# Extra waits on semaphores from the start of a block, placed ahead of selected GpSimd, TensorE and Sync instructions in the decode and back blocks

A Trainium2 kernel in raw Bass, reviewed for correctness before it was run.

## The reference

~~~python
import jax, jax.numpy as jnp
from jax import lax
import numpy as np
D_MODEL = 1024
BATCH = 1
SEQ = 256
DEPTH = 1
DEC_BATCH = 8
DEC_SEQ = 8
PAST_LEN = 2048
PAGE_SIZE = 128
HEAD_DIM = 64
H_A = 8
W_A = H_A * HEAD_DIM
MOBA_BLOCK = 256
MOBA_TOPK = 3
H_B = 8
KV_B = 2
GROUP_B = H_B // KV_B
W_B = H_B * HEAD_DIM
W_KVB = KV_B * HEAD_DIM
CMP_LEN = 32
CMP_STRIDE = 16
CMP_HID = 256
SEL_BLOCK = 64
SEL_TOPN = 16
SEL_LOCAL = 2
WINDOW = 512
D_FF = -(-8 * D_MODEL // (3 * 256)) * 256
Q_CHUNK = 128
N_ADA = 6
EPS = 1e-6
NEG_INF = -1e30
FORCE_SCORE = 1e9
_SPLIT_SIZES = (W_A, W_A, W_A, W_B) + (W_KVB,) * 6 + (H_B * 3, D_MODEL, D_MODEL)
SPLIT_AT = tuple(int(v) for v in np.cumsum(_SPLIT_SIZES)[:-1])
IN_WIDTH = int(sum(_SPLIT_SIZES))
kernel_name = 'moba_nsa_gated_parallel_decoder_step'
def _rmsnorm(x, g):
    xf = x.astype(jnp.float32)
    y = xf * lax.rsqrt(jnp.mean(xf * xf, axis=-1, keepdims=True) + EPS)
    return (y * g.astype(jnp.float32)).astype(x.dtype)
def _alibi_slopes(n):
    return jnp.exp2(-8.0 * (jnp.arange(n, dtype=jnp.float32) + 1.0) / n)
def _masked_softmax(s, mask, axis):
    s = jnp.where(mask, s, NEG_INF)
    e = jnp.where(mask, jnp.exp(s - jnp.max(s, axis=axis, keepdims=True)), 0.0)
    return e / jnp.maximum(jnp.sum(e, axis=axis, keepdims=True), 1e-30)
def _gathered_block_attn(q, k, v, idx, ok, offset, block, slopes):
    B, T, KV, G, Dh = q.shape
    L = k.shape[1]
    nb = -(-L // block)
    pad = ((0, 0), (0, nb * block - L), (0, 0), (0, 0))
    kb = jnp.pad(k, pad).reshape(B, nb, block, KV, Dh).transpose(0, 1, 3, 2, 4)
    vb = jnp.pad(v, pad).reshape(B, nb, block, KV, Dh).transpose(0, 1, 3, 2, 4)
    n = idx.shape[-1]
    qc = min(Q_CHUNK, T)
    nc = T // qc
    kv_ar = jnp.arange(KV)[None, :, None]
    inner = jnp.arange(block)
    scale = Dh ** -0.5
    def one(args):
        q_c, i_c, ok_c, b, p0 = args
        ks = kb[b, i_c, kv_ar]
        vs = vb[b, i_c, kv_ar]
        qpos = (p0 + jnp.arange(qc))[:, None, None, None]
        kpos = i_c[..., None] * block + inner
        s = jnp.einsum('qkgd,qknsd->qkgns', q_c.astype(jnp.float32), ks.astype(jnp.float32)) * scale
        s = s - slopes[None, :, :, None, None] * (qpos - kpos).astype(jnp.float32)[:, :, None]
        mask = (ok_c[..., None] & (kpos <= qpos))[:, :, None]
        p = _masked_softmax(s, mask, (-2, -1))
        return jnp.einsum('qkgns,qknsd->qkgd', p, vs.astype(jnp.float32)).astype(q_c.dtype)
    step = jnp.arange(B * nc)
    xs = (q.reshape(B * nc, qc, KV, G, Dh), idx.reshape(B * nc, qc, KV, n),
          ok.reshape(B * nc, qc, KV, n), step // nc, offset + (step % nc) * qc)
    return lax.map(one, xs).reshape(B, T, KV, G, Dh)
def _moba(q, k, v, offset, slopes):
    B, T, H = q.shape[:3]
    L = k.shape[1]
    nb = -(-L // MOBA_BLOCK)
    kp = jnp.pad(k, ((0, 0), (0, nb * MOBA_BLOCK - L), (0, 0), (0, 0)))
    kmean = jnp.mean(kp.reshape(B, nb, MOBA_BLOCK, H, HEAD_DIM).astype(jnp.float32), axis=2)
    own = ((offset + jnp.arange(T)) // MOBA_BLOCK)[None, :, None, None]
    gate = jnp.einsum('bthd,bnhd->bthn', q[:, :, :, 0].astype(jnp.float32), kmean)
    gate = jnp.where(jnp.arange(nb) < own, gate, NEG_INF)
    _, top = lax.top_k(gate, min(MOBA_TOPK, nb))
    idx = jnp.concatenate([top, jnp.broadcast_to(own, (B, T, H, 1))], axis=-1)
    ok = jnp.concatenate([top < own, jnp.ones((B, T, H, 1), bool)], axis=-1)
    return _gathered_block_attn(q, k, v, idx, ok, offset, MOBA_BLOCK, slopes.reshape(H, 1))
def _compress(k, pe, w1, b1, w2, b2):
    B, L, KV, Dh = k.shape
    r = CMP_LEN // CMP_STRIDE
    nseg = -(-L // CMP_STRIDE)
    kp = jnp.pad(k, ((0, 0), (0, nseg * CMP_STRIDE - L), (0, 0), (0, 0)))
    seg = kp.reshape(B, nseg, CMP_STRIDE, KV, Dh)
    n_cmp = nseg - r + 1
    blk = jnp.concatenate([seg[:, j:j + n_cmp] for j in range(r)], axis=2)
    blk = blk + pe[:, None, :]
    flat = jnp.swapaxes(blk, 2, 3).reshape(B, n_cmp, KV, CMP_LEN * Dh)
    return jax.nn.gelu(flat @ w1 + b1) @ w2 + b2
def _nsa_cmp_sel(q, k_cmp, v_cmp, k_sel, v_sel, offset, w, slopes):
    B, T = q.shape[:2]
    L = k_cmp.shape[1]
    qpos = offset + jnp.arange(T)
    ck = _compress(k_cmp, w['cmp_pe'][0], w['cmp_w1'][0], w['cmp_b1'][0], w['cmp_w2'][0], w['cmp_b2'][0])
    cv = _compress(v_cmp, w['cmp_pe'][1], w['cmp_w1'][1], w['cmp_b1'][1], w['cmp_w2'][1], w['cmp_b2'][1])
    n_cmp = ck.shape[1]
    c_end = jnp.arange(n_cmp) * CMP_STRIDE + (CMP_LEN - 1)
    s = jnp.einsum('btkgd,bnkd->btkgn', q.astype(jnp.float32), ck.astype(jnp.float32)) * HEAD_DIM ** -0.5
    p_cmp = _masked_softmax(s, (c_end[None, :] <= qpos[:, None])[None, :, None, None, :], -1)
    o_cmp = jnp.einsum('btkgn,bnkd->btkgd', p_cmp, cv.astype(jnp.float32)).astype(q.dtype)
    nsb = -(-L // SEL_BLOCK)
    c_start = jnp.arange(n_cmp)[:, None] * CMP_STRIDE
    s_start = jnp.arange(nsb)[None, :] * SEL_BLOCK
    overlap = ((c_start < s_start + SEL_BLOCK) & (c_start + CMP_LEN > s_start)).astype(jnp.float32)
    imp = jnp.einsum('btkgn,nj->btkj', p_cmp, overlap)
    cur = (qpos // SEL_BLOCK)[None, :, None, None]
    jr = jnp.arange(nsb)
    forced = (jr == 0) | ((jr <= cur) & (jr > cur - SEL_LOCAL))
    imp = jnp.where(jr <= cur, jnp.where(forced, FORCE_SCORE, imp), NEG_INF)
    _, idx = lax.top_k(imp, min(SEL_TOPN, nsb))
    o_sel = _gathered_block_attn(q, k_sel, v_sel, idx, idx <= cur, offset, SEL_BLOCK,
                                 slopes.reshape(KV_B, GROUP_B))
    return o_cmp, o_sel
def _window_attn(q, k, v, qpos, kpos, slopes):
    s = jnp.einsum('btkgd,bskd->btkgs', q.astype(jnp.float32), k.astype(jnp.float32)) * HEAD_DIM ** -0.5
    dist = (qpos[:, None] - kpos[None, :]).astype(jnp.float32)
    s = s - slopes[None, None, :, :, None] * dist[None, :, None, None, :]
    mask = (kpos[None, :] <= qpos[:, None]) & (kpos[None, :] > qpos[:, None] - WINDOW) & (kpos[None, :] >= 0)
    p = _masked_softmax(s, mask[None, :, None, None, :], -1)
    return jnp.einsum('btkgs,bskd->btkgd', p, v.astype(jnp.float32)).astype(q.dtype)
def _window_banded(q, k, v, slopes):
    B, T = q.shape[:2]
    qc = min(Q_CHUNK, T)
    nc = T // qc
    pad = ((0, 0), (WINDOW, 0), (0, 0), (0, 0))
    kp = jnp.pad(k, pad)
    vp = jnp.pad(v, pad)
    def one(c):
        t0 = c * qc
        q_c = lax.dynamic_slice_in_dim(q, t0, qc, axis=1)
        k_c = lax.dynamic_slice_in_dim(kp, t0, WINDOW + qc, axis=1)
        v_c = lax.dynamic_slice_in_dim(vp, t0, WINDOW + qc, axis=1)
        return _window_attn(q_c, k_c, v_c, t0 + jnp.arange(qc), t0 - WINDOW + jnp.arange(WINDOW + qc), slopes)
    o = lax.map(one, jnp.arange(nc))
    return jnp.moveaxis(o, 0, 1).reshape(q.shape)
def _layer_inputs(x, c, w):
    B, T, _ = x.shape
    mod = jax.nn.silu(c) @ w['w_ada'] + w['b_ada']
    shift1, scale1, gate1, shift2, scale2, gate2 = jnp.split(mod[:, None, :], N_ADA, axis=-1)
    u = _rmsnorm(x, w['g_attn']) * (1.0 + scale1) + shift1
    qa, ka, va, qb, kc, vc, ks, vs, kw, vw, gn, ga, gb = jnp.split(u @ w['w_in'], SPLIT_AT, axis=-1)
    kvh = lambda t: t.reshape(B, T, KV_B, HEAD_DIM)
    m = {
        'q_a': qa.reshape(B, T, H_A, 1, HEAD_DIM),
        'k_a': ka.reshape(B, T, H_A, HEAD_DIM),
        'v_a': va.reshape(B, T, H_A, HEAD_DIM),
        'q_b': qb.reshape(B, T, KV_B, GROUP_B, HEAD_DIM),
        'k_cmp': kvh(kc), 'v_cmp': kvh(vc),
        'k_sel': kvh(ks), 'v_sel': kvh(vs),
        'k_win': kvh(kw), 'v_win': kvh(vw),
        'g_nsa': jax.nn.sigmoid(gn).reshape(B, T, KV_B, GROUP_B, 3),
        'g_a': jax.nn.sigmoid(ga),
        'g_b': jax.nn.sigmoid(gb),
    }
    return m, (gate1, shift2, scale2, gate2)
def _layer_output(x, o_a, o_cmp, o_sel, o_win, m, ada, w):
    B, T, _ = x.shape
    gate1, shift2, scale2, gate2 = ada
    g = m['g_nsa']
    o_b = g[..., 0:1] * o_cmp + g[..., 1:2] * o_sel + g[..., 2:3] * o_win
    y_a = o_a.reshape(B, T, W_A) @ w['w_pa']
    y_b = o_b.reshape(B, T, W_B) @ w['w_pb']
    mixed = (m['g_a'] * y_a + m['g_b'] * y_b) @ w['w_out']
    x = x + gate1 * mixed
    h = _rmsnorm(x, w['g_ffn']) * (1.0 + scale2) + shift2
    a, b = jnp.split(h @ w['w_gu'], 2, axis=-1)
    return x + gate2 * ((jax.nn.silu(a) * b) @ w['w_down'])
def _prompt_layer(x, c, w, slopes_a, slopes_b):
    B, T, _ = x.shape
    m, ada = _layer_inputs(x, c, w)
    o_a = _moba(m['q_a'], m['k_a'], m['v_a'], 0, slopes_a)
    o_cmp, o_sel = _nsa_cmp_sel(m['q_b'], m['k_cmp'], m['v_cmp'], m['k_sel'], m['v_sel'], 0, w, slopes_b)
    o_win = _window_banded(m['q_b'], m['k_win'], m['v_win'], slopes_b.reshape(KV_B, GROUP_B))
    y = _layer_output(x, o_a, o_cmp, o_sel, o_win, m, ada, w)
    moba_kv = jnp.stack([m['k_a'], m['v_a']], axis=2)
    nsa_kv = jnp.stack([m['k_cmp'], m['v_cmp'], m['k_sel'], m['v_sel']], axis=2)
    keep = min(WINDOW, T)
    nsa_win = jnp.stack([m['k_win'], m['v_win']], axis=2)[:, T - keep:]
    return y, moba_kv, nsa_kv, nsa_win
def _past_rows(cache, page_table, slot):
    rows = cache[page_table, :, slot]
    DB, n_pages, page = rows.shape[:3]
    return rows.reshape(DB, n_pages * page, rows.shape[3], rows.shape[4])
def _sample_layer(x, c, cache_moba_kv, cache_nsa_kv, cache_nsa_win, page_table, w, slopes_a, slopes_b):
    DB, T, _ = x.shape
    past = page_table.shape[1] * cache_moba_kv.shape[1]
    n_buf = cache_nsa_win.shape[1]
    m, ada = _layer_inputs(x, c, w)
    full = lambda cache, slot, new: jnp.concatenate([_past_rows(cache, page_table, slot), new], axis=1)
    o_a = _moba(m['q_a'], full(cache_moba_kv, 0, m['k_a']), full(cache_moba_kv, 1, m['v_a']), past, slopes_a)
    o_cmp, o_sel = _nsa_cmp_sel(m['q_b'], full(cache_nsa_kv, 0, m['k_cmp']), full(cache_nsa_kv, 1, m['v_cmp']),
                                full(cache_nsa_kv, 2, m['k_sel']), full(cache_nsa_kv, 3, m['v_sel']),
                                past, w, slopes_b)
    win_all = jnp.concatenate([cache_nsa_win, jnp.stack([m['k_win'], m['v_win']], axis=2)], axis=1)
    o_win = _window_attn(m['q_b'], win_all[:, :, 0], win_all[:, :, 1], past + jnp.arange(T),
                         past - n_buf + jnp.arange(n_buf + T), slopes_b.reshape(KV_B, GROUP_B))
    y = _layer_output(x, o_a, o_cmp, o_sel, o_win, m, ada, w)
    moba_kv = jnp.stack([m['k_a'], m['v_a']], axis=2)
    nsa_kv = jnp.stack([m['k_cmp'], m['v_cmp'], m['k_sel'], m['v_sel']], axis=2)
    return y, moba_kv, nsa_kv, win_all[:, T:]
def setup_inputs(seed: int = 0) -> dict:
    key = jax.random.key(seed)
    ks = jax.random.split(key, 24)
    n_pages = PAST_LEN // PAGE_SIZE
    n_pool = 5 * DEC_BATCH * n_pages // 4
    n_buf = min(WINDOW, PAST_LEN)
    def nrm(k, shape, scale):
        return jax.random.normal(k, shape, jnp.float32) * scale
    page_table = jax.random.permutation(ks[0], n_pool)[:DEC_BATCH * n_pages].reshape(DEC_BATCH, n_pages).astype(jnp.int32)
    return {
        'x_prompt': nrm(ks[1], (BATCH, SEQ, D_MODEL), 1.0),
        'x_sample': nrm(ks[2], (DEC_BATCH, DEC_SEQ, D_MODEL), 1.0),
        'cache_moba_kv': nrm(ks[3], (n_pool, PAGE_SIZE, 2, H_A, HEAD_DIM), 1.0),
        'cache_nsa_kv': nrm(ks[4], (n_pool, PAGE_SIZE, 4, KV_B, HEAD_DIM), 1.0),
        'cache_nsa_win': nrm(ks[5], (DEC_BATCH, n_buf, 2, KV_B, HEAD_DIM), 1.0),
        'page_table': page_table,
        'c_prompt': nrm(ks[6], (BATCH, D_MODEL), 1.0),
        'c_sample': nrm(ks[7], (DEC_BATCH, D_MODEL), 1.0),
        'w_ada': nrm(ks[8], (D_MODEL, N_ADA * D_MODEL), 0.5 * D_MODEL ** -0.5),
        'b_ada': nrm(ks[9], (N_ADA * D_MODEL,), 0.02),
        'g_attn': 1.0 + nrm(ks[10], (D_MODEL,), 0.02),
        'w_in': nrm(ks[11], (D_MODEL, IN_WIDTH), D_MODEL ** -0.5),
        'cmp_pe': nrm(ks[12], (2, CMP_LEN, HEAD_DIM), 0.1),
        'cmp_w1': nrm(ks[13], (2, CMP_LEN * HEAD_DIM, CMP_HID), (CMP_LEN * HEAD_DIM) ** -0.5),
        'cmp_b1': nrm(ks[14], (2, CMP_HID), 0.02),
        'cmp_w2': nrm(ks[15], (2, CMP_HID, HEAD_DIM), CMP_HID ** -0.5),
        'cmp_b2': nrm(ks[16], (2, HEAD_DIM), 0.02),
        'w_pa': nrm(ks[17], (W_A, D_MODEL), W_A ** -0.5),
        'w_pb': nrm(ks[18], (W_B, D_MODEL), W_B ** -0.5),
        'w_out': nrm(ks[19], (D_MODEL, D_MODEL), D_MODEL ** -0.5),
        'g_ffn': 1.0 + nrm(ks[20], (D_MODEL,), 0.02),
        'w_gu': nrm(ks[21], (D_MODEL, 2 * D_FF), D_MODEL ** -0.5),
        'w_down': nrm(ks[22], (D_FF, D_MODEL), D_FF ** -0.5),
        'g_final': 1.0 + nrm(ks[23], (D_MODEL,), 0.02),
    }
def reference(x_prompt, x_sample, cache_moba_kv, cache_nsa_kv, cache_nsa_win, page_table, c_prompt, c_sample,
              w_ada, b_ada, g_attn, w_in, cmp_pe, cmp_w1, cmp_b1, cmp_w2, cmp_b2, w_pa, w_pb, w_out,
              g_ffn, w_gu, w_down, g_final):
    w = {'w_ada': w_ada, 'b_ada': b_ada, 'g_attn': g_attn, 'w_in': w_in, 'cmp_pe': cmp_pe,
         'cmp_w1': cmp_w1, 'cmp_b1': cmp_b1, 'cmp_w2': cmp_w2, 'cmp_b2': cmp_b2, 'w_pa': w_pa,
         'w_pb': w_pb, 'w_out': w_out, 'g_ffn': g_ffn, 'w_gu': w_gu, 'w_down': w_down}
    slopes_a = _alibi_slopes(H_A)
    slopes_b = _alibi_slopes(H_B)
    xp, xs = x_prompt, x_sample
    for _ in range(DEPTH):
        xp, moba_kv_prompt, nsa_kv_prompt, nsa_win_prompt = _prompt_layer(xp, c_prompt, w, slopes_a, slopes_b)
        xs, moba_kv_sample, nsa_kv_sample, nsa_win_sample = _sample_layer(
            xs, c_sample, cache_moba_kv, cache_nsa_kv, cache_nsa_win, page_table, w, slopes_a, slopes_b)
    y_prompt = _rmsnorm(xp, g_final)
    y_sample = _rmsnorm(xs, g_final)
    return (y_prompt, y_sample, moba_kv_prompt, nsa_kv_prompt, nsa_win_prompt,
            moba_kv_sample, nsa_kv_sample, nsa_win_sample)
_drawn_inputs = setup_inputs
def setup_inputs(seed=0):
    import zlib
    import numpy as np
    out = dict(_drawn_inputs(seed))
    spreads = {}
    factors = {'cache_nsa_kv': 2.994,
     'g_attn': 3.007,
     'cmp_pe': 8.0,
     'cmp_b1': 8.0,
     'cmp_b2': 8.0,
     'g_ffn': 8.0,
     'g_final': 2.914}
    for name, (base, spread) in spreads.items():
        noise = np.random.default_rng([zlib.crc32(name.encode()), seed]).standard_normal(out[name].shape)
        drawn = base * np.exp(spread * noise) if base else spread * noise
        out[name] = __import__('jax').numpy.asarray(drawn.astype(out[name].dtype))
    for name, factor in factors.items():
        out[name] = (out[name] * factor).astype(out[name].dtype)
    return out
~~~

## The kernel before

This version passed the check below.

Parts that the change does not touch are left out, as marked.

~~~python
from contextlib import ExitStack
import concourse.bass as bass
from concourse import mybir
F32 = mybir.dt.float32
I32 = mybir.dt.int32
U32 = mybir.dt.uint32
ALU = mybir.AluOpType
ACT = mybir.ActivationFunctionType
AX = mybir.AxisListType
P = 128
D = 1024
KT = D // P
SEQ = 256
NB = 8
T = 8
NS = NB * T
TOK = SEQ + NS
PAST = 2048
PAGE = 128
DH = 64
H = 8
KV = 2
G = H // KV
SEG = 16
NSEG = PAST // SEG
NCMP = NSEG - 1
PSEG = SEQ // SEG
PCMP = PSEG - 1
MB = 256
NMB = PAST // MB
MTOP = 3
SB = 64
NSB = PAST // SB
CAND = NSB - 2
STOP = 16 - 3
WIN = 512
FF = 2816
FT = FF // P
NADA = 6
EPS = 1e-6
NEG = -1e30
SCALE = DH ** -0.5
QA, KA, VA, QB, KC, GN, GA, GB = 0, 512, 1024, 1536, 2048, 2816, 2840, 3864
RKA, RVA, RKC, RKS, RVS, RKW, RVW, ROWW = 0, 512, 1024, 1280, 1408, 1536, 1664, 1792
SLOTS = 4
SLABW = 2048
V_ADA, V_GA, V_GF, V_GZ, V_B1, V_PE, V_B2, NVEC = 0, 48, 56, 64, 72, 76, 108, 109
C_GSUM, C_BDEC, C_BOWN, C_BWIN, C_TIE, C_TIE8 = 0, 64, 64 + PAST, 64 + PAST + 512, 64 + PAST + 1024, 64 + PAST + 1024 + CAND * CAND
C64W = C_TIE8 + 64
C_BP0, C_BP1, C_MADD, C_MMUL, CPW = 0, 1024, 3072, 3104, 3136
T_TILES = [(0, 128), (128, 128), (256, 64)]
class Steps:
    def __init__(self, eng, sem, base=0):
        self.eng, self.sem, self.base, self.n = eng, sem, base, 0
    def do(self, ins):
        self.n += 1
        ins.then_inc(self.sem, 1)
        self.eng.wait_ge(self.sem, self.base + self.n)
def front_block(nc, sem, t, d, ps):
    loaded, x_loaded, c_loaded = sem("f_loaded"), sem("f_x_loaded"), sem("f_c_loaded")
    slab_landed = [sem(f"f_slab_landed{s}") for s in range(SLOTS)]
    slab_used = [sem(f"f_slab_used{s}") for s in range(SLOTS)]
    silu_done, x_tr, vec_tr, c_tr = sem("f_silu"), sem("f_x_tr"), sem("f_vec_tr"), sem("f_c_tr")
    xT_dve, xT_act, vecT_done, cT_done = sem("f_xT_dve"), sem("f_xT_act"), sem("f_vecT"), sem("f_cT")
    ada_mm, mod_done, sq_done, ss_mm, root_done = sem("f_ada_mm"), sem("f_mod"), sem("f_sq"), sem("f_ss_mm"), sem("f_root")
    u_done, q_mm, q_dve, q_act = sem("f_u"), sem("f_q_mm"), sem("f_q_dve"), sem("f_q_act")
    row_mm, row_dve, row_act = sem("f_row_mm"), sem("f_row_dve"), sem("f_row_act")
    kt_tr, kt_dve, kt_act = sem("f_kt_tr"), sem("f_kt_dve"), sem("f_kt_act")
    dve_step, stored, spilled = sem("f_dve_step"), sem("f_stored"), sem("f_spilled")
    u_pre = sem("f_u_pre")
    slab, xn, cn, vecn = t["slab"], t["xn"], t["cn"], t["vecn"]
    xT, uT, sq, cT, vecT, mod = t["xT"], t["uT"], t["sq"], t["cT"], t["vecT"], t["mod"]
    ident, ones = t["ident"], t["ones"]
    rows_p, rows_s = t["rows_p"], t["rows_s"]
    NROWJ = 21
    def w_slab(w, c0, n):
        return w[:, c0:c0 + n] if isinstance(c0, int) else w[:, bass.ds(c0, n)]
    with nc.Block() as block:
        @block.sync
        def _(sp):
            sp.dma_start(ident[:, :], d["c_ident"]).then_inc(c_loaded, 16)
            sp.dma_start(cn[0:1, :], d["c_prompt"]).then_inc(c_loaded, 16)
            sp.dma_start(cn[1:1 + NB, :], d["c_sample"]).then_inc(c_loaded, 16)
            w_ada = d["w_ada"].rearrange("(k p) n -> p k n", p=P)
            with sp.Fori(0, NADA) as it:
                for s in range(SLOTS):
                    sp.wait_ge(slab_used[s], it)
                    sp.dma_start(slab[:, s, :].rearrange("p (k n) -> p k n", k=KT),
                                 w_ada[:, :, bass.ds(it * D + 256 * s, 256)]).then_inc(slab_landed[s], 16)
            w_in = d["w_in"].rearrange("(k p) n -> p k n", p=P)
            for j in range(11):
                s = j % SLOTS
                sp.wait_ge(slab_used[s], NADA + j // SLOTS)
                if j in (2, 3):
                    for n, (g, kv) in enumerate([(g, kv) for g in range(2) for kv in range(KV)]):
                        c0 = QB + kv * 256 + (2 * (j - 2) + g) * DH
                        sp.dma_start(slab[:, s, :].rearrange("p (k n) -> p k n", k=KT)[:, :, n * DH:n * DH + DH],
                                     w_in[:, :, c0:c0 + DH]).then_inc(slab_landed[s], 16)
                else:
                    c0 = [QA, QA + 256, 0, 0, KA, KA + 256, VA, VA + 256, KC, KC + 256, KC + 512][j]
                    sp.dma_start(slab[:, s, :].rearrange("p (k n) -> p k n", k=KT),
                                 w_in[:, :, c0:c0 + 256]).then_inc(slab_landed[s], 16)
            sp.wait_ge(u_done, 3 * KT + 1)
            sp.dma_start(d["spill_x"], xT[:, :, :].rearrange("p k n -> p (k n)")).then_inc(spilled, 16)
# ... lines 105 to 138 left out
        def _(pe):
# ... lines 140 to 145 left out
            with pe.Fori(0, NADA) as it:
                for s in range(SLOTS):
                    pe.wait_ge(slab_landed[s], it * 16 + 16)
                    for ct in range(2):
                        out = ps[6][:, bass.ds(it * 72 + (2 * s + ct) * 9, 9)]
# ... lines 151 to 168 left out
            for m in range(8):
                s, ct = m // 2, m % 2
                if ct == 0:
                    pe.wait_ge(slab_landed[s], 16 * NADA + (16 if s < 2 else 64))
                if m >= 2:
                    pe.wait_ge(q_dve if m % 2 == 0 else q_act, m - 1 if m % 2 else m)
# ... lines 175 to 181 left out
            for j in range(4, 11):
                s = j % SLOTS
                pe.wait_ge(slab_landed[s], 16 * (NADA + j // SLOTS + 1) + (48 if s in (2, 3) else 0))
                for i, (t0, n) in enumerate(T_TILES):
                    r = 3 * (j - 4) + i
# ... lines 187 to 302 left out
UNITS = [(br, qt) for br in (0, 2, 3) for qt in range(2)]
BR_MOBA, BR_CMP, BR_SEL, BR_WIN = range(4)
# ... lines 305 to 308 left out
def prompt_block(nc, sem, t, d, ps):
# ... lines 310 to 323 left out
    NU = len(UNITS)
# ... lines 325 to 586 left out
GROUPS = ([("moba", lq, hp) for lq in range(4) for hp in range(4)]
          + [grp for q in range(4) for grp in (("cmp", q, 0), ("cmp", q, 1), ("sel", q, 0))] + [("win", 0, 0)])
NG = len(GROUPS)
SCORED = [g for g in range(NG) if GROUPS[g][0] != "cmp"]
NM = len(SCORED)
EVEN, ODD = (NG + 1) // 2, NG // 2
N_SCORE = 9
N_RING, N_SMALL, N_OUT = 13, 4, 3
DVE_STEPS = 20
E_MOBA, E_WIN, E_CMP, E_SEL = range(4)
# ... lines 597 to 599 left out
def decode_block(nc, sem, t, d, ps):
    k_landed = [sem(f"d_k{s}") for s in range(8)]
    v_landed = [sem(f"d_v{s}") for s in range(8)]
    nsa_landed = [sem(f"d_nsa{s}") for s in range(2)]
    win_landed, table_landed, index_ready, staged_index = (sem("d_win"), sem("d_table"), sem("d_index"),
                                                                     sem("d_staged_index"))
    q_zeroed, q_staged, relaid, kept = sem("d_q_zeroed"), sem("d_q_staged"), sem("d_relaid"), sem("d_kept")
    tr, copied_dve, copied_act, scored, scores_taken = (sem("d_tr"), sem("d_copied_dve"), sem("d_copied_act"),
                                                        sem("d_scored"), sem("d_scores_taken"))
    ring_mm, ring_taken, small_mm, small_taken = sem("d_ring_mm"), sem("d_ring_taken"), sem("d_small_mm"), sem("d_small_taken")
    out_mm, out_taken, v_used = sem("d_out_mm"), sem("d_out_taken"), sem("d_v_used")
    max_done, exp_done, pc_ready, dve_step = sem("d_max"), sem("d_exp"), sem("d_pc"), sem("d_dve_step")
# ... lines 612 to 614 left out
    hid, ckT, cv, wkv, qa, qb = t["hid"], t["ckT"], t["cv"], t["wkv"], t["qa_cur"], t["qb_cur"]
    c64, ident, rows, oT = t["c64"], t["ident"], t["rows_s"], t["oT_s"]
    ident64 = ident[0:64, 0:64]
    OWN = PAST
    with nc.Block() as block:
        @block.sync
        def _(sp):
            table = d["page_table"].rearrange("b g -> g b")
            for s in range(PAGE // SEG):
                sp.dma_start(t["table"][s:P:PAGE // SEG, :], table, allow_slow_non_contiguous=True).then_inc(table_landed, 16)
            sp.dma_start(t["seg_col"][:, :], d["c_seg"]).then_inc(table_landed, 16)
            with sp.Fori(0, NB) as it:
                sp.wait_ge(out_mm, it * N_OUT)
                sp.dma_start(wkv[:, :, :].rearrange("p c x -> p (c x)"),
                             d["cache_nsa_win"].rearrange("b (p c) x -> p b (c x)", c=4)[:, bass.ds(it, 1), :]
                             .rearrange("p b x -> p (b x)")).then_inc(win_landed, 16)
        @block.gpsimd
        def _(pool):
            def gather(dst, src, which, offset, landed):
                pool.indirect_dma_start(out=dst, out_offset=None, in_=src,
                                        in_offset=bass.IndirectOffsetOnAxis(ap=t["index_now"][:, which:which + 1], axis=0),
                                        element_offset=offset).then_inc(landed, 16)
            def gather_k(lq, which):
                for l in range(4 * lq, 4 * lq + 4):
                    gather(Kr[:, l % 8, :], d["cache_moba_kv"], which, l * 1024, k_landed[l % 8])
            def gather_v(lq, which):
                for l in range(4 * lq, 4 * lq + 4):
                    gather(Vr[:, l % 8, :], d["cache_moba_kv"], which, l * 1024 + 512, v_landed[l % 8])
            def gather_nsa(q, which):
                gather(nsa[:, q % 2, :], d["cache_nsa_kv"], which, q * 2048, nsa_landed[q % 2])
            def stage_index(which, column):
                pool.tensor_copy(t["index_now"][:, which:which + 1], t["index"][:, column]).then_inc(staged_index, 1)
            def relay_quarter(it, q):
                pool.wait_ge(nsa_landed[q % 2], it * 32 + 16 * (q // 2 + 1))
                pool.wait_ge(tr, it * NG + (16 + 3 * (q - 1) + 2 if q else 0))
                src = nsa[:, q % 2, :].rearrange("p (a b x) -> p a b x", a=2, b=2)
                for a in range(2):
                    pool.tensor_copy(relay[:, a, :].rearrange("p (c b e) -> p c b e", c=4, b=2),
                                     src[:, a, :, 0:256].rearrange("p b (c e) -> p c b e", c=4)).then_inc(relaid, 1)
                pool.tensor_copy(vsel[:, 4 * q:4 * q + 4, :],
                                 nsa[:, q % 2, :].rearrange("p (l x) -> p l x", l=4)[:, :, 384:512]).then_inc(kept, 1)
            def sequence(it, odd, more):
                gather_after(tr, it * NG + 4, gather_k, 2, odd)
                gather_after(tr, it * NG + 8, gather_k, 3, odd)
                relay_quarter(it, 0)
                if more:
                    pool.wait_ge(v_used, it * 4)
                    stage_index(1 - odd, bass.ds(it + 1, 1))
                    pool.wait_ge(staged_index, it + 2)
                    gather_after(tr, it * NG + 12, gather_k, 0, 1 - odd)
                    gather_after(tr, it * NG + 16, gather_k, 1, 1 - odd)
                for q in range(4):
                    if q:
                        relay_quarter(it, q)
                    pool.wait_ge(kept, it * 4 + q + 1)
                    pool.wait_ge(relaid, it * 8 + 2 * q + 2)
                    if q < 2:
                        gather_after(tr, it * NG + 16 + 3 * (q + 1), gather_nsa, q + 2, odd)
                    elif more:
                        gather_after(tr, it * NG + 16 + 3 * (q + 1), gather_nsa, q - 2, 1 - odd)
                gather_after(v_used, it * 4 + 1, gather_v, 2, odd)
                gather_after(v_used, it * 4 + 2, gather_v, 3, odd)
                if more:
                    gather_after(v_used, it * 4 + 3, gather_v, 0, 1 - odd)
                    gather_after(v_used, it * 4 + 4, gather_v, 1, 1 - odd)
            def gather_after(used, count, gather_quarter, q, which):
                pool.wait_ge(used, count)
                gather_quarter(q, which)
            pool.memset(qa[:, :], 0.0).then_inc(q_zeroed, 1)
            pool.memset(qb[:, :], 0.0).then_inc(q_zeroed, 1)
            pool.wait_ge(index_ready, 1)
            stage_index(0, slice(0, 1))
            pool.wait_ge(staged_index, 1)
            gather_k(0, 0)
            gather_k(1, 0)
            gather_nsa(0, 0)
            gather_nsa(1, 0)
            gather_v(0, 0)
            gather_v(1, 0)
            with pool.Fori(0, NB - 2, 2) as it:
                sequence(it, 0, True)
                sequence(it + 1, 1, True)
            sequence(NB - 2, 0, True)
            sequence(NB - 1, 1, False)
        @block.tensor
        def _(pe):
            def transposes(it, g):
                kind, q, i = GROUPS[g]
                if g % 2 == 0:
                    pe.wait_ge(copied_dve, it * EVEN + g // 2)
                else:
                    pe.wait_ge(copied_act, it * ODD + g // 2)
                if kind == "moba":
                    for l in range(4 * q, 4 * q + 4):
                        if i == 0:
                            pe.wait_ge(k_landed[l % 8], it * 32 + 16 * (l // 8 + 1))
                    srcs = [Kr[:, l % 8, P * i:P * i + P] for l in range(4 * q, 4 * q + 4)]
                elif kind == "cmp":
                    pe.wait_ge(relaid, it * 8 + 2 * q + i + 1)
                    srcs = [relay[:, i, P * c:P * c + P] for c in range(4)]
                elif kind == "sel":
                    pe.wait_ge(nsa_landed[q % 2], it * 32 + 16 * (q // 2 + 1))
                    srcs = [nsa[:, q % 2, 512 * l + 256:512 * l + 384] for l in range(4)]
                else:
                    pe.wait_ge(win_landed, it * 16 + 16)
                    srcs = [wkv[:, c, 0:P] for c in range(4)]
                for n, src in enumerate(srcs):
                    last = pe.transpose(ps[g % 2][:, P * n:P * n + P], src, ident[:, :])
                last.then_inc(tr, 1)
            def score(it, g):
                kind, q, i = GROUPS[g]
                s, m = bank_of_scores(g), SCORED.index(g)
                if g % 2 == 0:
                    pe.wait_ge(copied_dve, it * EVEN + g // 2 + 1)
                else:
                    pe.wait_ge(copied_act, it * ODD + g // 2 + 1)
                if i == 0:
                    pe.wait_ge(scores_taken, it * N_SCORE + max(s - 1, 0))
                lhsT = qa[:, 64 * i:64 * i + 64] if kind == "moba" else qb[:, :]
                pe.matmul(ps[2 + s % 2][0:64, :], lhsT, KTr[:, m % 4, :], start=i == 0,
                          stop=kind != "moba" or i == 3).then_inc(scored, 1)
            def ring_bank(it, r):
                pe.wait_ge(ring_taken, it * N_RING + max(r - 1, 0))
                return ps[4 + r % 2]
            def prob_transposes(it, S, r):
                for n in range(2):
                    bank = ring_bank(it, r + n)
                    for i in range(8):
                        c0 = P * (8 * n + i)
                        last = pe.transpose(bank[:, 64 * i:64 * i + 64], S[:, c0:c0 + P], ident64)
                    last.then_inc(ring_mm, 1)
                pe.transpose(ring_bank(it, r + 2)[0:64, 0:64], S[:, OWN:OWN + 64], ident64).then_inc(ring_mm, 1)
            def sequence(it):
                pe.wait_ge(q_staged, it * 4 + 4)
                pe.wait_ge(small_taken, it * N_SMALL)
                for hp in range(4):
                    pe.matmul(ps[7][0:64, 0:64], qa[:, 64 * hp:64 * hp + 64], t["kaT_s"][:, hp, :],
                              start=hp == 0, stop=hp == 3)
                pe.matmul(ps[7][0:64, 64:128], qb[:, :], t["ksT_s"][:, :], start=True, stop=True)
                pe.matmul(ps[7][0:64, 128:192], qb[:, :], t["kwT_s"][:, :], start=True, stop=True).then_inc(small_mm, 1)
                for g in range(NG):
                    transposes(it, g)
                    if g >= 2 and g - 2 in SCORED:
                        score(it, g - 2)
                score(it, NG - 2)
                score(it, NG - 1)
                pe.wait_ge(copied_dve, it * EVEN + 14)
                pe.wait_ge(copied_act, it * ODD + 13)
                for w in range(2):
                    for ht in range(2):
                        out = ring_bank(it, 2 * w + ht)[:, 0:2 * NCMP]
                        compress(pe, out, w1, XT, w, ht, NCMP).then_inc(ring_mm, 1)
                bank = ring_bank(it, 4)
                compressed_keys(pe, bank, t, hid, 0, NCMP).then_inc(ring_mm, 1)
                bank = ring_bank(it, 5)
                compressed_values(pe, bank, t, hid, 0, NCMP).then_inc(ring_mm, 1)
                pe.wait_ge(ring_taken, it * N_RING + 5)
                pe.wait_ge(small_taken, it * N_SMALL + 1)
                pe.matmul(ps[7][0:64, 0:NCMP], qb[:, :], ckT[:, 0:NCMP], start=True, stop=True).then_inc(small_mm, 1)
                pe.wait_ge(exp_done, it * 4 + E_MOBA + 1)
                prob_transposes(it, Sm, 6)
                pe.wait_ge(out_taken, it * N_OUT)
                for l in range(SEG):
                    if l % 8 == 0:
                        pe.wait_ge(ring_taken, it * N_RING + 7 + l // 8)
                    if l == 8:
                        pe.wait_ge(pc_ready, it + 1)
                        pe.wait_ge(small_taken, it * N_SMALL + 2)
                        pe.matmul(ps[7][0:64, 0:NCMP], c64[:, C_GSUM:C_GSUM + 64], Sc[:, 0:NCMP], start=True, stop=True)\
                          .then_inc(small_mm, 1)
                    pe.wait_ge(v_landed[l % 8], it * 32 + 16 * (l // 8 + 1))
                    last = pe.matmul(ps[6][0:64, :], PTm[:, l, :], Vr[:, l % 8, :], start=l == 0, stop=False)
                    if l % 4 == 3:
                        last.then_inc(v_used, 1)
                pe.wait_ge(ring_taken, it * N_RING + 9)
                pe.matmul(ps[6][0:64, :], PTm[0:64, SEG, :], rows[:, RVA:RVA + 512], start=False, stop=True)\
                  .then_inc(out_mm, 1)
                pe.wait_ge(exp_done, it * 4 + E_WIN + 1)
                bank = ring_bank(it, 9)
                pe.transpose(bank[0:NCMP, 0:64], Sc[:, 0:NCMP], ident64)
                for c in range(4):
                    pe.transpose(bank[:, 64 * (1 + c):64 * (2 + c)], Sw[:, P * c:P * c + P], ident64)
                pe.transpose(bank[0:64, 320:384], Sw[:, WIN:WIN + 64], ident64).then_inc(ring_mm, 1)
                pe.wait_ge(ring_taken, it * N_RING + 10)
                pe.wait_ge(out_taken, it * N_OUT + 1)
                pe.matmul(ps[6][0:64, 0:P], PTw[0:NCMP, 0, :], cv[0:NCMP, :], start=True, stop=True)
                for c in range(4):
                    pe.matmul(ps[6][0:64, P:2 * P], PTw[:, 1 + c, :], wkv[:, c, P:2 * P], start=c == 0, stop=False)
                pe.matmul(ps[6][0:64, P:2 * P], PTw[0:64, 5, :], rows[:, RVW:RVW + P], start=False, stop=True)\
                  .then_inc(out_mm, 1)
                pe.wait_ge(exp_done, it * 4 + E_SEL + 1)
                prob_transposes(it, Ss, 10)
                pe.wait_ge(out_taken, it * N_OUT + 2)
                pe.wait_ge(kept, it * 4 + 4)
                for l in range(SEG):
                    if l % 8 == 0:
                        pe.wait_ge(ring_taken, it * N_RING + 11 + l // 8)
                    pe.matmul(ps[6][0:64, 0:P], PTs[:, l, :], vsel[:, l, :], start=l == 0, stop=False)
                pe.wait_ge(ring_taken, it * N_RING + 13)
                pe.matmul(ps[6][0:64, 0:P], PTs[0:64, SEG, :], rows[:, RVS:RVS + P], start=False, stop=True)\
                  .then_inc(out_mm, 1)
                pe.wait_ge(out_taken, it * N_OUT + 3)
                pe.wait_ge(small_taken, it * N_SMALL + 3)
                for n in range(4):
                    pe.transpose(ps[7][:, 64 * n:64 * n + 64], t["Om"][:, P * n:P * n + P], ident64)
                for n in range(3):
                    last = pe.transpose(ps[7][:, 256 + 64 * n:320 + 64 * n], t["On"][:, n, :], ident64)
                last.then_inc(small_mm, 1)
            with pe.Fori(0, NB) as it:
                sequence(it)
        def group_copy(eng, copy, it, g, done):
            kind, q, i = GROUPS[g]
            eng.wait_ge(tr, it * NG + g + 1)
            if kind == "cmp":
                eng.wait_ge(ring_mm, it * N_RING)
                dst = XT[:, :, :, 2 * q + i, :].rearrange("p w v s -> p (w v) s")
                copy(dst, ps[g % 2][:, :].rearrange("p (c s) -> p c s", c=4)).then_inc(done, 1)
            else:
                m = SCORED.index(g)
                eng.wait_ge(scored, it * NM + max(m - 3, 0))
                copy(KTr[:, m % 4, :], ps[g % 2][:, :]).then_inc(done, 1)
        @block.scalar
        def _(act):
            def copy(dst, src):
                return act.activation(dst, src, ACT.Copy)
            def stage_queries(b):
                cols = bass.ds(b * T, T) if not isinstance(b, int) else slice(b * T, b * T + T)
                for half in range(2):
                    rows64 = slice(DH * half, DH * half + DH)
                    copy(qa[rows64, 8 * half:8 * half + 320].rearrange("p (g c) -> p g c", c=80)[:, :, 0:T],
                         t["qaT_s"][rows64, :, cols]).then_inc(q_staged, 1)
                    copy(qb[rows64, 32 * half:32 * half + 32].rearrange("p (g c) -> p g c", c=T),
                         t["qbT_s"][rows64, :, cols]).then_inc(q_staged, 1)
            def exp(it, which, S, n):
                act.wait_ge(max_done, it * 4 + which + 1)
                act.activation(S[:, 0:n], S[:, 0:n], ACT.Exp, bias=t["nmax"][:, which:which + 1],
                               accum_out=t["sums"][:, which:which + 1]).then_inc(exp_done, 1)
            def prob_copies(it, PT, r):
                for n in range(2):
                    act.wait_ge(ring_mm, it * N_RING + r + n + 1)
                    copy(PT[:, 8 * n:8 * n + 8, :].rearrange("p l r -> p (l r)"), ps[4 + (r + n) % 2][:, :])\
                        .then_inc(ring_taken, 1)
                act.wait_ge(ring_mm, it * N_RING + r + 3)
                copy(PT[0:64, SEG, :], ps[4 + r % 2][0:64, 0:64]).then_inc(ring_taken, 1)
            act.wait_ge(q_zeroed, 2)
            stage_queries(0)
            with act.Fori(0, NB) as it:
# ... lines 862 to 865 left out
                for w in range(2):
                    for ht in range(2):
                        r = 2 * w + ht
                        act.wait_ge(ring_mm, it * N_RING + r + 1)
                        act.activation(hid[:, w, ht, :], ps[4 + r % 2][:, 0:2 * NCMP], ACT.Gelu_apprx_tanh,
                                       bias=t["hbias"][:, r:r + 1]).then_inc(ring_taken, 1)
                act.wait_ge(ring_mm, it * N_RING + 5)
                act.activation(ckT[:, 0:NCMP], ps[4][:, 0:NCMP], ACT.Identity, bias=t["vecT"][:, V_B2:V_B2 + 1])\
                   .then_inc(ring_taken, 1)
                act.wait_ge(ring_mm, it * N_RING + 6)
                copy(cv[0:NCMP, :], ps[5][0:NCMP, 0:P]).then_inc(ring_taken, 1)
                prob_copies(it, PTm, 6)
                exp(it, E_CMP, Sc, NCMP)
                act.wait_ge(ring_mm, it * N_RING + 10)
                copy(PTw[0:NCMP, 0, :], ps[5][0:NCMP, 0:64])
                copy(PTw[:, 1:5, :].rearrange("p c r -> p (c r)"), ps[5][:, 64:320])
# ... lines 882 to 887 left out
        def _(dve):
# ... lines 889 to 916 left out
            dve.tensor_scalar(t["index"][:, :], t["table"][:, :], float(PAGE // SEG), t["seg_col"][:, 0:1],
                              ALU.mult, ALU.add).then_inc(index_ready, 1)
            dve.memset(t["sel_mask"][:, :], 0.0).then_inc(index_ready, 1)
            dve.wait_ge(index_ready, 2)
            with dve.Fori(0, NB) as it:
                steps = Steps(dve, dve_step, it * DVE_STEPS)
                dve.wait_ge(small_mm, it * N_SMALL + 1)
                own = c64[:, C_BOWN:C_BOWN + 512].rearrange("p (b u) -> p b u", u=64)[:, bass.ds(it, 1), :]\
                    .rearrange("p b u -> p (b u)")
                for n, dst in enumerate([Sm[:, OWN:OWN + 64], Ss[:, OWN:OWN + 64], Sw[:, WIN:WIN + 64]]):
                    last = dve.scalar_tensor_tensor(dst, ps[7][0:64, 64 * n:64 * n + 64], SCALE, own, ALU.mult, ALU.add)
                last.then_inc(small_taken, 1)
# ... lines 929 to 994 left out
def back_block(nc, sem, t, d, ps):
    slab_landed = [sem(f"b_slab_landed{s}") for s in range(SLOTS)]
    slab_used = [sem(f"b_slab_used{s}") for s in range(SLOTS)]
    x_back, o_back, exp_landed, o_whole = sem("b_x_back"), sem("b_o_back"), sem("b_expand"), sem("b_o_whole")
    gn_mm, gn_done, ge_mm, ge_taken, ob_done = sem("b_gn_mm"), sem("b_gn"), sem("b_ge_mm"), sem("b_ge"), sem("b_ob")
    gate_mm, gate_done, y_mm, z_part, z_done = (sem("b_gate_mm"), sem("b_gate"), sem("b_y_mm"), sem("b_z_part"),
                                                sem("b_z"))
    mix_mm, x_step, x_done = sem("b_mix_mm"), sem("b_x_step"), sem("b_x")
    sq_done, ss_mm, root_done, h_pre, h_done = sem("b_sq"), sem("b_ss_mm"), sem("b_root"), sem("b_h_pre"), sem("b_h")
    a_mm, b_mm, silu_done, f_done = sem("b_a_mm"), sem("b_b_mm"), sem("b_silu"), sem("b_f")
    down_mm, y_done, y_tr, y_act, y_dve, dve_step, stored = (sem("b_down_mm"), sem("b_y"), sem("b_y_tr"), sem("b_y_act"),
                                                             sem("b_y_dve"), sem("b_dve_step"), sem("b_stored"))
    slab, xT, uT, oT, sq = t["slab"], t["xT"], t["uT"], t["oT"], t["sq"]
    gn, ex, ob, zT, GT, gates, prod, yn = (t["gn"], t["expand"], t["ob"], t["zT"], t["GT"], t["gates"], t["prod"],
                                           t["yn"])
    mod, ident = t["mod"], t["ident"]
    N_MIX, N_OUT, N_GU, N_DOWN = 1, 17, 21, 43
    with nc.Block() as block:
        @block.sync
        def _(sp):
            def load(n, it, dst, src):
                s = n % SLOTS
                if n >= SLOTS:
                    sp.wait_ge(slab_used[s], n // SLOTS + it)
                sp.dma_start(dst, src).then_inc(slab_landed[s], 16)
            w_in = d["w_in"].rearrange("(k p) n -> p k n", p=P)
            load(0, 0, slab[:, 0, 0:192].rearrange("p (k n) -> p k n", k=KT), w_in[:, :, GN:GN + 24])
            sp.dma_start(uT[:, :, :].rearrange("p k n -> p (k n)"), d["spill_u"]).then_inc(x_back, 16)
            sp.dma_start(xT[:, :, :].rearrange("p k n -> p (k n)"), d["spill_x"]).then_inc(x_back, 16)
            w_pa = d["w_pa"].rearrange("(k p) n -> p k n", p=P)
            w_pb = d["w_pb"].rearrange("(v g e) n -> v e g n", v=KV, g=G)
            with sp.Fori(0, 4) as it:
                for i in range(4):
                    n = N_MIX + i
                    s = n % SLOTS
                    if s:
                        sp.wait_ge(slab_used[s], it)
                    else:
                        sp.wait_ge(slab_used[s], it + 1)
                    cols = bass.ds(it * 256, 256)
                    if i < 2:
                        sp.dma_start(slab[:, s, :].rearrange("p (k n) -> p k n", k=KT),
                                     w_in[:, :, bass.ds(it * 256 + (GB if i else GA), 256)]).then_inc(slab_landed[s], 16)
                    elif i == 2:
                        sp.dma_start(slab[:, s, 0:1024].rearrange("p (k n) -> p k n", k=4), w_pa[:, :, cols])\
                          .then_inc(slab_landed[s], 16)
                    else:
                        for v in range(KV):
                            sp.dma_start(slab[DH * v:DH * v + DH, s, 0:1024].rearrange("p (k n) -> p k n", k=4),
                                         w_pb[v][:, :, cols]).then_inc(slab_landed[s], 16)
            w_out = d["w_out"].rearrange("(k p) n -> p k n", p=P)
            for i in range(4):
                load(N_OUT + i, 0, slab[:, (N_OUT + i) % SLOTS, :].rearrange("p (k n) -> p k n", k=KT),
                     w_out[:, :, 256 * i:256 * i + 256])
            w_gu = d["w_gu"].rearrange("(k p) n -> p k n", p=P)
            def gu(n, it, col):
                load(n, it, slab[:, n % SLOTS, :].rearrange("p (k n) -> p k n", k=KT), w_gu[:, :, bass.ds(col, 256)])
            with sp.Fori(0, 5) as it:
                for i in range(4):
                    gu(N_GU + i, it, it * 512 + 256 * (i // 2) + FF * (i % 2))
            for i in range(2):
                gu(N_GU + 20 + i, 0, 2560 + FF * i)
            w_down = d["w_down"].rearrange("(f p) n -> p f n", p=P)
            def down(n, it, tile):
                load(n, it, slab[:, n % SLOTS, :].rearrange("p (f n) -> p f n", f=2), w_down[:, bass.ds(tile, 2), :])
            down(N_DOWN, 0, 0)
            with sp.Fori(0, 2) as it:
                for i in range(4):
                    down(N_DOWN + 1 + i, it, it * 8 + 2 + 2 * i)
            for i in range(2):
                down(N_DOWN + 9 + i, 0, 18 + 2 * i)
            for i, (t0, n) in enumerate(T_TILES):
                sp.wait_ge(y_act, i + 1)
                sp.wait_ge(y_dve, i + 1)
                dst = d["y_sample"] if i == 2 else d["y_prompt"][t0:t0 + n, :]
# ... lines 1070 to 1081 left out
        def _(pe):
            pe.wait_ge(x_back, 32)
            pe.wait_ge(slab_landed[0], 16)
            for k in range(KT):
                last = pe.matmul(ps[0][0:24, 0:TOK], slab[:, 0, 24 * k:24 * k + 24], uT[:, k, :],
# ... lines 1087 to 1102 left out
            with pe.Fori(0, 4) as it:
                for m in range(2):
                    for i in range(4):
                        s = (N_MIX + i) % SLOTS
                        bank = ps[4 * m + i]
                        if m == 0:
                            pe.wait_ge(slab_landed[s], it * (32 if i == 3 else 16) + {0: 16, 1: 16, 2: 16, 3: 48}[i])
                        pe.wait_ge(z_done, it * 2)
                        if i < 2:
# ... lines 1112 to 1125 left out
            def landed(n, it=0):
                s = n % SLOTS
                pe.wait_ge(slab_landed[s], it * 16 + 16 * (n // SLOTS + 1) + (64 if s == (N_MIX + 3) % SLOTS else 0))
            pe.wait_ge(z_done, 8)
            for m in range(KT):
# ... lines 1131 to 1291 left out
def build(nc, d):
    with ExitStack() as persist:
        def sb(stack, name, shape, dt=F32):
            return stack.enter_context(nc.sbuf_tensor("t_" + name, shape, dt))
        def sem(name):
            return persist.enter_context(nc.semaphore(name))
# ... lines 1298 to 1305 left out
        ps = [persist.enter_context(nc.psum_tensor(f"ps{i}", [P, 512], F32)) for i in range(8)]
# ... lines 1307 to 1342 left out
        with ExitStack() as late:
            for name, shape in [("xT", [P, KT, TOK]), ("uT", [P, KT, TOK]), ("sq", [P, KT, TOK]), ("oT", [P, 4, 4, TOK]),
# ... lines 1345 to 1347 left out
                t[name] = late.enter_context(nc.sbuf_tensor("b_" + name, shape, F32))
            back_block(nc, sem, t, d, ps)
_OUTS = [("y_prompt", (1, 256, 1024)), ("y_sample", (8, 8, 1024)), ("moba_kv_prompt", (1, 256, 2, 8, 64)),
# ... lines 1351 to 1353 left out
def constants():
# ... lines 1355 to 1358 left out
    row_h, row_t = np.repeat(np.arange(H), T), np.tile(np.arange(T), H)
# ... lines 1360 to 1391 left out
def kernel(**inputs):
# ... lines 1393 to 1404 left out
    for name, a in arrays.items():
        if name in shapes:
            arrays[name] = a = a.reshape(shapes[name])
        d[name] = nc.dram_tensor(name, a.shape, mybir.dt.from_np(a.dtype), kind="ExternalInput").ap()
# ... lines 1409 to 1411 left out
    for name, _ in _OUTS:
        d[name] = nc.dram_tensor(name, flat[name], F32, kind="ExternalOutput").ap()
    for name, shape in [("spill_x", (P, KT * TOK)), ("spill_u", (P, KT * TOK)), ("spill_o", (P, 16 * SEQ))]:
        d[name] = nc.dram_tensor(name, shape, F32, kind="Internal").ap()
# ... lines 1416 to 1419 left out
~~~

## The change

A small helper, `apart(eng, started)`, makes an engine wait for the value 1 on a semaphore that rises near the start of the block. It sits between a loop-dependent wait and the instruction behind it, so that the two are separate in the engine's stream. The decode block uses `index_ready` for GpSimd copies and gathers, and `q_zeroed` for TensorE transposes and matmuls. The back block uses `slab_landed[0]` for the weight loads of the mixing loop. Data flow and all existing waits and increments stay the same.

~~~diff
--- before.py
+++ after.py
@@ -55,8 +55,10 @@
     def do(self, ins):
         self.n += 1
         ins.then_inc(self.sem, 1)
         self.eng.wait_ge(self.sem, self.base + self.n)
+def apart(eng, started):
+    eng.wait_ge(started, 1)
 def front_block(nc, sem, t, d, ps):
     loaded, x_loaded, c_loaded = sem("f_loaded"), sem("f_x_loaded"), sem("f_c_loaded")
     slab_landed = [sem(f"f_slab_landed{s}") for s in range(SLOTS)]
     slab_used = [sem(f"f_slab_used{s}") for s in range(SLOTS)]
@@ -646,8 +648,9 @@
                 pool.tensor_copy(t["index_now"][:, which:which + 1], t["index"][:, column]).then_inc(staged_index, 1)
             def relay_quarter(it, q):
                 pool.wait_ge(nsa_landed[q % 2], it * 32 + 16 * (q // 2 + 1))
                 pool.wait_ge(tr, it * NG + (16 + 3 * (q - 1) + 2 if q else 0))
+                apart(pool, index_ready)
                 src = nsa[:, q % 2, :].rearrange("p (a b x) -> p a b x", a=2, b=2)
                 for a in range(2):
                     pool.tensor_copy(relay[:, a, :].rearrange("p (c b e) -> p c b e", c=4, b=2),
                                      src[:, a, :, 0:256].rearrange("p b (c e) -> p c b e", c=4)).then_inc(relaid, 1)
@@ -678,8 +681,9 @@
                     gather_after(v_used, it * 4 + 3, gather_v, 0, 1 - odd)
                     gather_after(v_used, it * 4 + 4, gather_v, 1, 1 - odd)
             def gather_after(used, count, gather_quarter, q, which):
                 pool.wait_ge(used, count)
+                apart(pool, index_ready)
                 gather_quarter(q, which)
             pool.memset(qa[:, :], 0.0).then_inc(q_zeroed, 1)
             pool.memset(qb[:, :], 0.0).then_inc(q_zeroed, 1)
             pool.wait_ge(index_ready, 1)
@@ -740,11 +744,15 @@
                 for n in range(2):
                     bank = ring_bank(it, r + n)
                     for i in range(8):
                         c0 = P * (8 * n + i)
+                        if i == 0:
+                            apart(pe, q_zeroed)
                         last = pe.transpose(bank[:, 64 * i:64 * i + 64], S[:, c0:c0 + P], ident64)
                     last.then_inc(ring_mm, 1)
-                pe.transpose(ring_bank(it, r + 2)[0:64, 0:64], S[:, OWN:OWN + 64], ident64).then_inc(ring_mm, 1)
+                bank = ring_bank(it, r + 2)
+                apart(pe, q_zeroed)
+                pe.transpose(bank[0:64, 0:64], S[:, OWN:OWN + 64], ident64).then_inc(ring_mm, 1)
             def sequence(it):
                 pe.wait_ge(q_staged, it * 4 + 4)
                 pe.wait_ge(small_taken, it * N_SMALL)
                 for hp in range(4):
@@ -779,19 +787,22 @@
                         pe.wait_ge(ring_taken, it * N_RING + 7 + l // 8)
                     if l == 8:
                         pe.wait_ge(pc_ready, it + 1)
                         pe.wait_ge(small_taken, it * N_SMALL + 2)
+                        apart(pe, q_zeroed)
                         pe.matmul(ps[7][0:64, 0:NCMP], c64[:, C_GSUM:C_GSUM + 64], Sc[:, 0:NCMP], start=True, stop=True)\
                           .then_inc(small_mm, 1)
                     pe.wait_ge(v_landed[l % 8], it * 32 + 16 * (l // 8 + 1))
                     last = pe.matmul(ps[6][0:64, :], PTm[:, l, :], Vr[:, l % 8, :], start=l == 0, stop=False)
                     if l % 4 == 3:
                         last.then_inc(v_used, 1)
                 pe.wait_ge(ring_taken, it * N_RING + 9)
+                apart(pe, q_zeroed)
                 pe.matmul(ps[6][0:64, :], PTm[0:64, SEG, :], rows[:, RVA:RVA + 512], start=False, stop=True)\
                   .then_inc(out_mm, 1)
                 pe.wait_ge(exp_done, it * 4 + E_WIN + 1)
                 bank = ring_bank(it, 9)
+                apart(pe, q_zeroed)
                 pe.transpose(bank[0:NCMP, 0:64], Sc[:, 0:NCMP], ident64)
                 for c in range(4):
                     pe.transpose(bank[:, 64 * (1 + c):64 * (2 + c)], Sw[:, P * c:P * c + P], ident64)
                 pe.transpose(bank[0:64, 320:384], Sw[:, WIN:WIN + 64], ident64).then_inc(ring_mm, 1)
@@ -810,12 +821,14 @@
                     if l % 8 == 0:
                         pe.wait_ge(ring_taken, it * N_RING + 11 + l // 8)
                     pe.matmul(ps[6][0:64, 0:P], PTs[:, l, :], vsel[:, l, :], start=l == 0, stop=False)
                 pe.wait_ge(ring_taken, it * N_RING + 13)
+                apart(pe, q_zeroed)
                 pe.matmul(ps[6][0:64, 0:P], PTs[0:64, SEG, :], rows[:, RVS:RVS + P], start=False, stop=True)\
                   .then_inc(out_mm, 1)
                 pe.wait_ge(out_taken, it * N_OUT + 3)
                 pe.wait_ge(small_taken, it * N_SMALL + 3)
+                apart(pe, q_zeroed)
                 for n in range(4):
                     pe.transpose(ps[7][:, 64 * n:64 * n + 64], t["Om"][:, P * n:P * n + P], ident64)
                 for n in range(3):
                     last = pe.transpose(ps[7][:, 256 + 64 * n:320 + 64 * n], t["On"][:, n, :], ident64)
@@ -1030,8 +1043,9 @@
                     if s:
                         sp.wait_ge(slab_used[s], it)
                     else:
                         sp.wait_ge(slab_used[s], it + 1)
+                    apart(sp, slab_landed[0])
                     cols = bass.ds(it * 256, 256)
                     if i < 2:
                         sp.dma_start(slab[:, s, :].rearrange("p (k n) -> p k n", k=KT),
                                      w_in[:, :, bass.ds(it * 256 + (GB if i else GA), 256)]).then_inc(slab_landed[s], 16)
~~~

## The check

The check is the build for the chip, then a run in the instruction-level simulator with its race detector on. The run must end, and the outputs must be finite and agree with the reference within bounds. The ways it can end:

A. it passes
B. a data race: two accesses to the same memory (SBUF, PSUM or DRAM) that nothing orders, a PSUM bank conflict among them
C. a semaphore race: a wait that different increments can meet, or an increment or clear that is not ordered with a wait and can change what the wait sees
D. deadlock or hang: instructions wait on each other for ever, whether the build finds the cycle, the simulator stops, or the run times out
E. NaN or inf turns up in an output or on the way
F. wrong values: finite, but they differ from the reference by more than the check allows
G. a read of memory that was never written or still holds another tile's data, or an access out of bounds
H. the build refuses the kernel: no space, an operand or instruction that the hardware rules do not allow, or a check of the builder such as low-precision accumulation
I. the chip stops the program with an error

## The review, before the run

The change adds waits, removes none, and adds no increment, buffer or semaphore. Three things can break: a wait that is never met, a wait the race detector finds ambiguous, and a build error.

**GpSimd on `index_ready`.** The increments are the DVE `tensor_scalar` (to 1) and the DVE memset of `sel_mask` (to 2), both before DVE's loop. GpSimd already runs `pool.wait_ge(index_ready, 1)` before the first gather. Every later `apart(pool, index_ready)` in `relay_quarter` and `gather_after` therefore asks for a value already observed. Nothing lowers it. It cannot block or reorder anything.

**TensorE on `q_zeroed`.** GpSimd raises it twice, with the unconditional memsets of `qa` and `qb` that open its program. ACT waits `act.wait_ge(q_zeroed, 2)` before staging queries. Each TensorE trip begins with `pe.wait_ge(q_staged, it * 4 + 4)`. Both increments thus precede every `apart(pe, q_zeroed)` through ACT, and the value is 2 on all eight trips. Asking for 1 where an engine makes two increments already occurs in the version that passed: TensorE waits for `relaid` at `2*q + i + 1` between two GpSimd copies.

**Sync on `slab_landed[0]`.** This place deserves the least trust. It is a DMA semaphore, the target is 1 rather than a multiple of 16, and later DMAs raise the same semaphore.
- Sync issues `load(0, 0, ...)` with no wait, because n < SLOTS, so its 16 always arrives. In trip 0, i = 0..2, it is the only DMA on slot 0. Only that DMA can meet the wait, and TensorE need not act first. No hang.
- Slot 0 is next loaded at i = 3, since n = 4 and s = 0. `sp.wait_ge(slab_used[s], it + 1)` precedes it, and TensorE signals that only after its wait for 16. The first DMA's increment therefore comes before the next ones are issued.
- At i = 3 two DMAs (v = 0, 1) add 32 per trip. At the start of trip 1 they have landed before Sync waits for 1: `sp.wait_ge(slab_used[s], it)` comes first, and TensorE signals that only after its wait for 48. The value is 48, and the 16 is already ordered before Sync, so no increment in flight decides the wait.
- A partial count would be unsafe as proof that data landed; the Trainium skill's page "DMA: Bandwidth & Descriptors" says only the full 16 proves that. Nothing here relies on it that way. Sync does not read the slab, slot reuse is still guarded by `slab_used[s]`, and TensorE still waits for 16 and then for `it * 32 + 48`.

**Ring bank of `prob_transposes`.** The rewritten last transpose calls `ring_bank(it, r + 2)` first, so the wait on `ring_taken` and the choice of bank `4 + r % 2` are as before. The increments of `ring_mm` still number 3 per call: two in the loop and one after. `N_RING` = 13 still adds up: 4 + 2 + 3 + 1 + 3.

**Other counts.** `small_mm`, `out_mm` and `v_used` increments stay on the same instructions. The wait at l == 8 sits inside the `if`, before the GSUM matmul. The matmul's operands and its increment are untouched.

**Deadlock.** Each new wait depends only on an unconditional early instruction: two memsets on GpSimd, the index calculation on DVE, and the first slab load. In the back block, Sync issues the `x_back` loads before the loop, so the new wait does not hold them back.

**Scope and build.** `apart` is at module level. `index_ready` and `q_zeroed` belong to `decode_block`, and `slab_landed` to `back_block`. Several waits in a row already occur, for example `out_taken`, `kept` and `ring_taken` before the selected-value matmuls.

**Numerics, reads and layouts.** No operand, shape, dtype or order of accumulation changes, and no new read exists.

The remaining doubt is whether the checker dislikes a target of 1 on a DMA semaphore, or a wait that overlaps later DMA increments of that semaphore.

A 0.88, B 0.02, C 0.05, D 0.02, E 0.003, F 0.007, G 0.005, H 0.01, I 0.005

Forecast: A

## The result

The version failed with a semaphore race.

~~~text
SemaphoreRace: SP (I-4801) waits for semaphore $208 b_slab_landed0 >= 1, which can be met part-way through SP (I-3564) (incremented it to 16): on hardware the wait may pass before all of it has landed.
~~~

## The repair

A later version passed the same check. Against the failing version:

~~~diff
--- before.py
+++ after.py
@@ -50,20 +50,20 @@
 C_BP0, C_BP1, C_MADD, C_MMUL, CPW = 0, 1024, 3072, 3104, 3136
 T_TILES = [(0, 128), (128, 128), (256, 64)]
 class Steps:
     def __init__(self, eng, sem, base=0):
         self.eng, self.sem, self.base, self.n = eng, sem, base, 0
     def do(self, ins):
         self.n += 1
         ins.then_inc(self.sem, 1)
         self.eng.wait_ge(self.sem, self.base + self.n)
-def apart(eng, started):
-    eng.wait_ge(started, 1)
+def apart(eng, started, value=1):
+    eng.wait_ge(started, value)
 def front_block(nc, sem, t, d, ps):
     loaded, x_loaded, c_loaded = sem("f_loaded"), sem("f_x_loaded"), sem("f_c_loaded")
     slab_landed = [sem(f"f_slab_landed{s}") for s in range(SLOTS)]
     slab_used = [sem(f"f_slab_used{s}") for s in range(SLOTS)]
     silu_done, x_tr, vec_tr, c_tr = sem("f_silu"), sem("f_x_tr"), sem("f_vec_tr"), sem("f_c_tr")
     xT_dve, xT_act, vecT_done, cT_done = sem("f_xT_dve"), sem("f_xT_act"), sem("f_vecT"), sem("f_cT")
     ada_mm, mod_done, sq_done, ss_mm, root_done = sem("f_ada_mm"), sem("f_mod"), sem("f_sq"), sem("f_ss_mm"), sem("f_root")
     u_done, q_mm, q_dve, q_act = sem("f_u"), sem("f_q_mm"), sem("f_q_dve"), sem("f_q_act")
     row_mm, row_dve, row_act = sem("f_row_mm"), sem("f_row_dve"), sem("f_row_act")
@@ -1038,19 +1038,19 @@
             w_pb = d["w_pb"].rearrange("(v g e) n -> v e g n", v=KV, g=G)
             with sp.Fori(0, 4) as it:
                 for i in range(4):
                     n = N_MIX + i
                     s = n % SLOTS
                     if s:
                         sp.wait_ge(slab_used[s], it)
                     else:
                         sp.wait_ge(slab_used[s], it + 1)
-                    apart(sp, slab_landed[0])
+                    apart(sp, slab_landed[0], 16)
                     cols = bass.ds(it * 256, 256)
                     if i < 2:
                         sp.dma_start(slab[:, s, :].rearrange("p (k n) -> p k n", k=KT),
                                      w_in[:, :, bass.ds(it * 256 + (GB if i else GA), 256)]).then_inc(slab_landed[s], 16)
                     elif i == 2:
                         sp.dma_start(slab[:, s, 0:1024].rearrange("p (k n) -> p k n", k=4), w_pa[:, :, cols])\
                           .then_inc(slab_landed[s], 16)
                     else:
                         for v in range(KV):
~~~

## Which parts matter

Each of these was run through the same check:

- only the part of the repair at lines 59 to 60 (from `def apart(eng, started):`) of the failing version: failed with a semaphore race, as before

## Why

**The lines.** `apart` waits for a fixed count of 1: `eng.wait_ge(started, 1)`. In the back block, Sync calls it as `apart(sp, slab_landed[0])`. In the printed code that semaphore is raised only by DMAs, each with `.then_inc(slab_landed[s], 16)`.

**The arithmetic.** Sync's first load is `load(0, 0, slab[:, 0, 0:192]...)`. It goes to slot 0 with no wait, because `n >= SLOTS` is false, and it takes `b_slab_landed0` from 0 to 16. This is the only increment of that semaphore that ends at 16, so it is the message's I-3564.

The 16 is not one step. The Trainium skill's page "DMA: Bandwidth & Descriptors" says a DMA's engines finish independently and the count climbs as each part lands. Only the full 16 means that all of it has landed. A wait for 1 can pass at any value from 1 to 15, with I-3564 still in flight. This is what the message states: the wait "can be met part-way through SP (I-3564)".

**Which waits are exposed.** In trip 0, i = 0 to 2 have `s` of 1, 2 and 3. Their preceding wait is `sp.wait_ge(slab_used[s], it)`, a wait for 0, which orders nothing against the slot 0 load. Nothing else before them on Sync waits for that load.

At i = 3, `sp.wait_ge(slab_used[s], it + 1)` comes first. It depends on the release of slot 0, whose line is left out but which has to follow TensorE's read, and TensorE ran `pe.wait_ge(slab_landed[0], 16)` before reading the slot. From then on the first 16 is complete, and a wait for 1 is settled. The message does not say which of the exposed waits I-4801 is.

**The repair.** The line that removes the fault is `apart(sp, slab_landed[0], 16)`. The count of 16 can be met only when the whole first load has landed. Later slot 0 DMAs cannot supply the missing part, because they are issued after i = 3's wait on `slab_used[0]`.

The new parameter in `def apart(eng, started, value=1):` only makes that call possible. Run on its own, it failed with the same semaphore race. The call with the old two-argument helper was not run; Python would refuse it for its extra argument.

**The other new waits.** The `apart(pool, index_ready)` and `apart(pe, q_zeroed)` calls still wait for 1 in the passing version, so they have no part in the failure. Those semaphores rise by 1 per compute instruction, so a count of 1 is one whole instruction.

**Cure or silence.** The repair makes the wait mean what its count says. No data depended on it: the version before had no wait at this place and passed. Slot reuse is guarded by `slab_used`, and TensorE has its own waits for full counts. Removing the Sync call should therefore also pass (not run). What the wait for 16 costs in time is not shown.

## On a chip

The early pass can happen on the chip: the page "DMA: Bandwidth & Descriptors" describes completion counts that climb as the engines land their parts. In this kernel it would do no harm to the outputs, because the version before had no wait there, passed, and ordered its data by `slab_used` and TensorE's full-count waits. This rests on that page and the code; no run on a chip is shown.

## The review in hindsight

The review found the right line, called it the place of least trust and even wrote that a partial count is unsafe as proof that data landed. It then put most of the suspicion aside on two steps, and kept a target of 1 on a DMA semaphore as part of its remaining doubt, with C at 0.05.

The first was "Only that DMA can meet the wait". That is true and rules out a hang, but the review went on to look for ambiguity only between different DMAs, as if a DMA's 16 were one event. The same review cited the rule that the increment arrives in parts, so one DMA is enough to make a wait for 1 ambiguous. Its conclusion that "no increment in flight decides the wait" was worked out for trip 1 only. In trip 0, at i = 0, the first load can itself be in flight and decide the wait.

The second was "Nothing here relies on it that way". This is true of the data, but it assumed that the race detector judges a wait by its use. The check is on the wait and the increments that can meet it.

The precedent it offered for `q_zeroed`, `relaid`, fits there, but it is a compute semaphore raised by 1, so it says nothing about a DMA's. The DMA waits printed in full use whole multiples of 16, such as `pe.wait_ge(slab_landed[0], 16)`. That contrast was visible before any run. The closings for `index_ready` and `q_zeroed` were right.

## What to carry to other kernels

For every new wait on a DMA semaphore, compare the count with the sums of whole increments: a count that falls inside one DMA's 16, at a wait that nothing orders after that DMA's completion, is a semaphore race in this check even if that DMA is the only one in flight on the semaphore and no data depends on the wait. When one helper with a fixed count serves several semaphores, check at each call whether the semaphore rises by 1 per compute instruction or by 16 per DMA.
